# A change to a kernel

A Trainium2 kernel in Tile. Each change is traced through the code before it is run; then its result is given, and at the end why.

## The inputs

From the reference program:

~~~python
D_MODEL = 1024
BATCH = 1
SEQ = 512
DEPTH = 2
N_BRANCH = 3
BRANCH_WIDTH = 512
HG_HEADS = 8
HG_DK = 128
HG_DV = BRANCH_WIDTH // HG_HEADS
HG_FDIM = HG_HEADS * HG_DK
HG_CHUNK = 64
HG_MIN_FORGET = 1e-6
DIL_GROUPS = ((128, 1), (512, 4), (2048, 16))
DIL_HEADS = 8
DIL_HEAD_DIM = BRANCH_WIDTH // DIL_HEADS
ALIBI_MAX_BIAS = 8.0
MASK_VALUE = -1e30
MLA_HEADS = 4
MLA_NOPE = 128
MLA_ROPE = 64
MLA_V = BRANCH_WIDTH // MLA_HEADS
MLA_Q_RANK = 384
MLA_KV_RANK = 256
MLA_Q_BLOCK = 128
ROPE_THETA = 10000.0
LN_EPS = 1e-5
RMS_EPS = 1e-6
DEEPNORM_ALPHA = (2 * DEPTH) ** 0.25
DEEPNORM_BETA = (8 * DEPTH) ** -0.25
N_IN = sum(n for _, n in IN_SPLITS)
kernel_name = 'hybrid_hgrn2_dilated_mla_encoder'
F32 = jnp.float32
_drawn_inputs = setup_inputs
def setup_inputs(seed: int = 0) -> dict:
    key = jax.random.key(seed)
    ks = jax.random.split(key, 16)
    n = jax.random.normal
    L = DEPTH
    return {
        'x': n(ks[0], (BATCH, SEQ, D_MODEL), F32),
        'positions': jnp.broadcast_to(jnp.arange(SEQ, dtype=jnp.int32)[None, :], (BATCH, SEQ)),
        'w_in': n(ks[1], (L, D_MODEL, N_IN), F32) * D_MODEL ** -0.5,
        'b_in': n(ks[2], (L, N_IN), F32) * 0.02,
        'hg_lb_fwd': n(ks[3], (L, HG_FDIM), F32) * 0.5,
        'hg_lb_bwd': n(ks[4], (L, HG_FDIM), F32) * 0.5,
        'hg_norm': 1.0 + 0.01 * n(ks[5], (L, BRANCH_WIDTH), F32),
        'mla_q_norm': 1.0 + 0.01 * n(ks[6], (L, MLA_Q_RANK), F32),
        'mla_kv_norm': 1.0 + 0.01 * n(ks[7], (L, MLA_KV_RANK), F32),
        'w_uq': n(ks[8], (L, MLA_Q_RANK, MLA_HEADS * (MLA_NOPE + MLA_ROPE)), F32) * MLA_Q_RANK ** -0.5,
        'w_ukv': n(ks[9], (L, MLA_KV_RANK, MLA_HEADS * (MLA_NOPE + MLA_V)), F32) * MLA_KV_RANK ** -0.5,
        'w_branch': n(ks[10], (L, N_BRANCH, BRANCH_WIDTH, D_MODEL), F32) * (DEEPNORM_BETA * BRANCH_WIDTH ** -0.5),
        'w_out': n(ks[11], (L, D_MODEL, D_MODEL), F32) * (DEEPNORM_BETA * D_MODEL ** -0.5),
        'ln_g': 1.0 + 0.01 * n(ks[12], (L, D_MODEL), F32),
        'ln_b': 0.01 * n(ks[13], (L, D_MODEL), F32),
    }
def setup_inputs(seed=0):
    import zlib
    import numpy as np
    out = dict(_drawn_inputs(seed))
    spreads = {}
    factors = {'b_in': 8.0,
     'hg_lb_fwd': 8.0,
     'hg_lb_bwd': 8.0,
     'hg_norm': 8.0,
     'mla_q_norm': 8.0,
     'mla_kv_norm': 8.0,
     'w_uq': 8.0,
     'w_ukv': 7.394,
     'ln_g': 4.068,
     'ln_b': 3.873}
    for name, (base, spread) in spreads.items():
        noise = np.random.default_rng([zlib.crc32(name.encode()), seed]).standard_normal(out[name].shape)
        drawn = base * np.exp(spread * noise) if base else spread * noise
        out[name] = jnp.asarray(drawn.astype(out[name].dtype))
    for name, factor in factors.items():
        out[name] = (out[name] * factor).astype(out[name].dtype)
    return out
~~~

## The kernel

This version passes the check below. Parts that the changes do not touch are left out, as marked.

~~~python
from contextlib import ExitStack
import numpy as np
import concourse.bass as bass
import concourse.tile as tile
from concourse import mybir
from concourse._compat import with_exitstack
F32 = mybir.dt.float32
F32R = mybir.dt.float32r
I32 = mybir.dt.int32
U8 = mybir.dt.uint8
AF = mybir.ActivationFunctionType
ALU = mybir.AluOpType
AX = mybir.AxisListType
PSUM = bass.MemoryType.PSUM
DRAM = bass.MemoryType.DRAM
D = 1024
S = 512
DEPTH = 2
KT = D // 128
NT = S // 128
HG_HEADS = 8
DIL_HEADS = 8
MLA_HEADS = 4
ALPHA = float((2 * DEPTH) ** 0.25)
QK_SCALE = float((128 + 64) ** -0.5)
LN_EPS = 1e-5
RMS_EPS = 1e-6
MIN_FORGET = 1e-6
MASKED = 1e30
KEY_SCALE = 2.0 ** -40
BUFS = {"a2": 16, "f2": 8, "acc": 8, "a4": 4, "f4": 6}
C_HQ, C_FF, C_FB, C_HI, C_HG = 0, 1024, 2048, 3072, 3584
C_DQ = (4096, 5632, 7168)
C_DK = (4608, 6144, 7680)
C_DV = (5120, 6656, 8192)
C_DG, C_CQ, C_CKV, C_KR, C_MG, C_MERGE = 8704, 9216, 9600, 9856, 9920, 10432
HG_LEVELS = (8, 16, 32, 64)
PI = float(np.pi)
def bias_col(c):
    return c // 128 if c <= C_KR else 78 + (c - C_MG) // 128
N_BIAS = 106
P_HGN, P_QN, P_KVN = 106, 110, 113
N_PAR = 115
def slopes():
    n = 3 * DIL_HEADS
    return np.asarray(2.0 ** (-8.0 * (np.arange(n) + 1) / n), dtype=np.float32)
def host_tables():
    i = np.arange(128)
    masks = np.zeros((128, len(HG_LEVELS), 128), np.int32)
    for n, m in enumerate(HG_LEVELS):
        a, b = i[:, None], i[None, :]
        masks[:, n, :] = (a // (2 * m) == b // (2 * m)) & (a // m != b // m)
    ident = np.eye(128, dtype=np.float32)
    big = np.float32(MASKED)
    c = np.arange(256)
    rel = np.abs(c[None, :] - 64 - i[:, None])
    mid = np.where(rel <= 64, rel.astype(np.float32), big)
    q3 = np.where(i < 64, 64 + i, i - 64)
    rel = np.abs(i[None, :] - q3[:, None])
    end = np.where(rel <= 64, rel.astype(np.float32), big)
    rel = np.abs(i[None, :] - i[:, None])
    g1 = np.where(rel <= 64, (4 * rel).astype(np.float32), big)
    ratio = 2.0 ** (-8.0 / 3.0)
    g2 = np.where(rel % 4 == 0, (4 * rel * ratio).astype(np.float32), big)
    sl = slopes()
    qs = np.zeros((128, 3, 4), np.float32)
    for g in range(3):
        for hp in range(4):
            for half in range(2):
                ref = sl[(min(g, 1)) * DIL_HEADS + 2 * hp + half]
                qs[64 * half:64 * half + 64, g, hp] = -(64.0 ** -0.5) / ref
    inv = np.float32(1.0) / (10000.0 ** (np.arange(32) / 32)).astype(np.float32)
    inv = np.tile(inv, 4)[:, None]
    consts = np.concatenate(
        [ident, mid, end, g1, g2, qs.reshape(128, 12), inv, np.ones((128, 1), np.float32)], axis=1
    ).astype(np.float32)
    return np.ascontiguousarray(consts), np.ascontiguousarray(masks.reshape(128, -1))
W_BLOCKS = {}
def _w_blocks():
# ... lines 80 to 99 left out
WARM = 2
ROT = ((0, 0, 64), (64, 32, 32), (96, 0, 32))
TM_BIAS = {C_HI: 0, C_DV[0]: 1, C_DV[1]: 2, C_DV[2]: 3}
# ... lines 103 to 105 left out
    blocks = np.empty((DEPTH, len(W_BLOCKS), 128, 1024), f)
# ... lines 107 to 141 left out
        for d, c, wd in ROT:
# ... lines 143 to 151 left out
    consts, masks = host_tables()
# ... lines 153 to 157 left out
N_CONST = 782
def fap(ap, off, dims):
    return bass.AP(ap.tensor, ap.offset + off, [list(ap.ap[0])] + [list(d) for d in dims])
def bcast(ap, dims):
    return bass.AP(ap.tensor, ap.offset, [list(ap.ap[0])] + [list(d) for d in dims])
@with_exitstack
def tile_encoder(ctx: ExitStack, tc: tile.TileContext, x, xt, positions, blocks, wuq, wuh, par_in, brow, lbp,
                 ln_g, ln_b, consts, masks, out):
    nc = tc.nc
    V, A = nc.vector, nc.scalar
    cst = ctx.enter_context(tc.tile_pool(name="cst", bufs=1))
    xp = ctx.enter_context(tc.tile_pool(name="xp", bufs=1))
    wraw = ctx.enter_context(tc.tile_pool(name="wraw", bufs=2))
    wsp = ctx.enter_context(tc.tile_pool(name="wsp", bufs=3))
    t2p = ctx.enter_context(tc.tile_pool(name="t2p", bufs=1))
    t4p = ctx.enter_context(tc.tile_pool(name="t4p", bufs=1))
    t8p = ctx.enter_context(tc.tile_pool(name="t8p", bufs=3))
    sm = ctx.enter_context(tc.tile_pool(name="sm", bufs=2))
    dram = ctx.enter_context(tc.tile_pool(name="dram", bufs=2, space=DRAM))
    ps_mm = ctx.enter_context(tc.tile_pool(name="ps_mm", bufs=4, space=PSUM))
    ps_at = ctx.enter_context(tc.tile_pool(name="ps_at", bufs=3, space=PSUM))
    ps_o = ctx.enter_context(tc.tile_pool(name="ps_o", bufs=1, space=PSUM))
    def t2(name, dt=F32, tag="a2"):
        return t2p.tile([128, 512], dt, tag=tag, bufs=BUFS[tag], name=name)
    def t4(name, dt=F32, tag="f4"):
        return t4p.tile([128, 2, 512], dt, tag=tag, bufs=BUFS[tag], name=name)
    def mm_bank(name):
        return ps_mm.tile([128, 512], F32, tag="mm", name=name)
    def at_bank(name):
        return ps_at.tile([128, 512], F32, tag="at", name=name)
    def o_bank(name):
        return ps_o.tile([128, 512], F32, tag="o", name=name)
    def after(first, *before):
        for b in before:
            tc.add_manual_dep(first.ins, b.ins.name, mybir.DependencyInfo(
                mybir.DependencyClass.Sync, mybir.DependencyReason.DATA), reason="together")
    con = cst.tile([128, N_CONST], F32, name="con")
    mask = cst.tile([128, len(HG_LEVELS) * 128], U8, name="mask")
    ident = con[:, O_ID:O_ID + 128]
    one_col = con[:, O_ONE:O_ONE + 1]
    def split(src, name, dst=None):
        if dst is None:
            dst = (t2(name + "h", F32R), t2(name + "l", F32R))
        hi, lo = dst
        A.copy(hi, src)
        V.tensor_tensor(lo, src, hi.bitcast(F32), ALU.subtract)
        return hi, lo
    def rsqrt(v, n, name):
        ti = sm.tile([128, n], I32, tag=f"rq_i{n}", name=name + "i")
        y = sm.tile([128, n], F32, tag=f"rq_y{n}", name=name + "y")
        t = sm.tile([128, n], F32, tag=f"rq_t{n}", name=name + "t")
        h = sm.tile([128, n], F32, tag=f"rq_h{n}", name=name + "h")
        V.tensor_scalar(ti, v.bitcast(I32), 1, None, ALU.logical_shift_right)
        V.tensor_scalar(y.bitcast(I32), ti, -1.0, 1597463007.0, ALU.mult, ALU.add)
        V.tensor_scalar(h, v, -0.5, None, ALU.mult)
        for _ in range(3):
# ... lines 214 to 217 left out
    def w_split(raw, name, eng=None):
        hi = wsp.tile(list(raw.shape), F32R, tag="whi", name=name + "h")
        lo = wsp.tile(list(raw.shape), F32R, tag="wlo", name=name + "l")
        A.copy(hi, raw)
        (eng or nc.gpsimd).tensor_tensor(lo, raw, hi.bitcast(F32), ALU.subtract)
        return hi, lo
    def w_load(src, shape, name):
        raw = wraw.tile([128] + list(shape), F32, tag="raw", name=name + "r")
        nc.sync.dma_start(fap(raw, 0, [[1, int(np.prod(shape))]]), src)
        return raw
    def w_chunk(l, key, shape, name):
        hgrn = key[0] == "tm" or key[0] == "fm" and key[1] < C_HG
        return w_split(w_load(blocks[l, W_BLOCKS[key]], shape, name), name, V if hgrn else None)
    def w_in_fm(l, c0):
        return w_chunk(l, ("fm", c0), (KT, 128), f"w{l}_{c0}")
    PASSES = ((0, 0), (0, 1), (1, 0))
    def mm3(ps, lhs, rhs, kt, late=False):
        steps = [(a, b, k) for a, b in PASSES for k in range(kt)]
        if late:
            steps.sort(key=lambda t: (t[2], t[1]))
        for n, (a, b, k) in enumerate(steps):
            nc.tensor.matmul(ps, lhs(a, k), rhs(b, k), start=n == 0, stop=n == 3 * kt - 1)
    def fm(xs, name, lhs, kt=KT, late=False):
        ps = mm_bank(name)
        mm3(ps, lhs, lambda b, k: xs[b][k], kt, late)
        return ps
    def tm(chunks, xs, name, residues=False):
        banks = [mm_bank(f"{name}_{tt}") for tt in range(NT)]
        for j, w in enumerate(chunks):
            for tt, ps in enumerate(banks):
                toks = slice(tt, None, 4) if residues else slice(tt * 128, tt * 128 + 128)
                steps = [(a, b, k) for a, b in ((0, 0), (1, 0), (0, 1)) for k in range(2)]
                for n, (a, b, k) in enumerate(steps):
                    nc.tensor.matmul(ps, xs[a][2 * j + k][:, toks], w[b][:, k],
                                     start=j == 0 and n == 0, stop=j == 3 and n == 5)
        return banks
    def rope_tables():
        cos = cst.tile([128, S], F32, name="cos")
        sin = cst.tile([128, S], F32, name="sin")
        krt = cst.tile([128, S], F32, name="krt")
# ... lines 258 to 264 left out
        def rnd(o, i, scale):
            V.tensor_scalar(o, i, scale, magic, ALU.mult, ALU.add)
            V.tensor_scalar(o, o, -magic, None, ALU.add)
        def frac_(o):
            rnd(w, o, 1.0)
            V.tensor_tensor(o, o, w, ALU.subtract)
        first = True
        src = ang
# ... lines 273 to 311 left out
    PI_LO = float(np.nextafter(np.float32(np.pi), np.float32(0)))
    def lower_bounds():
        p = cst.tile([128, 2, 2, 8], F32, name="lbp")
        e = cst.tile([128, 2, 2, 8], F32, name="lbe")
        m = cst.tile([128, 2, 8], F32, name="lbm")
# ... lines 317 to 325 left out
        lb = cst.tile([128, 2, 2, 8], F32, name="lb")
        oml = cst.tile([128, 2, 2, 8], F32, name="oml")
# ... lines 328 to 333 left out
    xh = xp.tile([128, KT, S], F32R, name="xh")
    xl = xp.tile([128, KT, S], F32R, name="xl")
    def xparts():
        return ([xh[:, k] for k in range(KT)], [xl[:, k] for k in range(KT)])
    def transpose_x(src, tt):
        for half in range(2):
            ps = at_bank(f"xps{tt}_{half}")
            for k in range(4):
                kk = 4 * half + k
                nc.tensor.transpose(ps[:, k * 128:k * 128 + 128], src[:, kk * 128:kk * 128 + 128], ident)
            v = ps.rearrange("p (k t) -> p k t", k=4)
            dst = (slice(None), slice(4 * half, 4 * half + 4), slice(tt * 128, tt * 128 + 128))
            A.copy(xh[dst], v)
            V.tensor_tensor(xl[dst], v, xh[dst].bitcast(F32), ALU.subtract)
    zeros = t2("zeros")
    V.memset(zeros, 0.0)
    A.copy(sm.tile([128, 1], F32, tag="nm", name="warm"), zeros[:, 0:1])
    def load_x(k):
        raw = t2(f"x0_{k}")
        nc.sync.dma_start(raw, xt[k])
        split(raw, None, (xh[:, k], xl[:, k]))
    FIRST = (C_HQ, C_FF, C_FB)
    first_raw, first_w = [], []
    for half in range(2):
        ks = slice(4 * half, 4 * half + 4)
        for i, c in enumerate(FIRST):
            if not half:
                first_raw.append(wraw.tile([128, KT, 128], F32, tag="raw", name=f"w0_{c}r") if i else
                                 fap(t4(f"w0_{c}r", tag="a4"), 0, [[128, KT], [1, 128]]))
                first_w.append([wsp.tile([128, KT, 128], F32R, tag=t, name=f"w0_{c}{t}") for t in ("whi", "wlo")])
            raw, (hi, lo) = first_raw[i], first_w[i]
            nc.sync.dma_start(fap(raw[:, ks], 0, [[1, 512]]), blocks[0, W_BLOCKS["fm", c], :, 512 * half:512 * half + 512])
            A.copy(hi[:, ks], raw[:, ks])
            V.tensor_tensor(lo[:, ks], raw[:, ks], hi[:, ks].bitcast(F32), ALU.subtract)
            if not i:
                for k in range(4 * half, 4 * half + 4):
                    load_x(k)
    nc.sync.dma_start(con, consts)
    mask_i = fap(t4("mask_i", I32), 0, [[1, len(HG_LEVELS) * 128]])
    nc.sync.dma_start(mask_i, masks)
    V.tensor_copy(mask, mask_i)
    def layer(l, x_src, need_next):
        X = xparts()
        par = cst.tile([128, N_PAR], F32, tag="par", name=f"par{l}")
        npar = cst.tile([128, N_BIAS], F32, tag="npar", name=f"npar{l}")
        hpar = cst.tile([128, N_BIAS], F32, tag="hpar", name=f"hpar{l}")
# ... lines 380 to 383 left out
        def pb(c):
            return par[:, bias_col(c):bias_col(c) + 1]
        def nb(c):
            return npar[:, bias_col(c):bias_col(c) + 1]
        def hb(c):
            return hpar[:, bias_col(c):bias_col(c) + 1]
        pre = {}
        def start_tiles(cs):
            ws = first_w if l == 0 else [w_in_fm(l, c) for c in cs]
            for c in cs:
                pre[c] = mm_bank(f"st{c}_{l}")
            for n in range(WARM if l == 0 else 0):
                nc.tensor.matmul(pre[cs[0]], zeros[:, :128], zeros, start=n == 0, stop=False)
            for half in range(2):
                for c, w in zip(cs, ws):
                    if l == 0:
                        steps = [(a, b, k) for k in range(4 * half, 4 * half + 4) for a, b in PASSES]
# ... lines 401 to 407 left out
        def in_fm(c0, name):
            if c0 in pre:
                return pre.pop(c0)
            w = w_in_fm(l, c0)
            return fm(X, f"{name}{l}", lambda a, k: w[a][:, k])
        def in_tm(c0, name, residues=False):
            dst = t8p.tile([128, NT, 512], F32, tag="t8", name=f"{name}{l}")
            bb = t2(f"{name}b{l}", tag="f2")
            nc.sync.dma_start(bb, bass.AP(brow.tensor, brow.offset + (4 * l + TM_BIAS[c0]) * 512, [[0, 128], [1, 512]]))
            ch = [w_chunk(l, ("tm", c0, j), (2, 512), f"w{l}_{c0}_{j}") for j in range(4)]
            for tt, ps in enumerate(tm(ch, X, f"{name}{l}", residues=residues)):
                V.tensor_tensor(dst[:, tt], ps, bb, ALU.add)
            return dst
        def silu_tile(c0, name, tanh):
            ps = in_fm(c0, name)
            s = t2(f"{name}s{l}", tag="f2")
            if tanh:
                z = t2(f"{name}z{l}")
                A.activation(s, ps, AF.Tanh, bias=hb(c0), scale=0.5)
                V.tensor_scalar(z, ps, pb(c0), 0.5, ALU.add, ALU.mult)
                V.scalar_tensor_tensor(s, s, 1.0, z, ALU.add, ALU.mult)
            else:
                A.activation(s, ps, AF.Sigmoid, bias=pb(c0))
                V.scalar_tensor_tensor(s, ps, pb(c0), s, ALU.add, ALU.mult)
            return s
        def rms_rstd(sq, width, name):
            ps = at_bank(f"{name}ms{l}")
            for tt in range(NT):
                nc.tensor.matmul(ps[:, tt:tt + 1], sq[:, tt * 128:tt * 128 + 128], one_col,
                                 start=tt == 0, stop=tt == NT - 1, skip_group_check=True)
            ms = sm.tile([128, NT], F32, tag="rms_v", name=f"{name}v{l}")
            V.tensor_scalar(ms, ps[:, :NT], 1.0 / width, RMS_EPS, ALU.mult, ALU.add)
            return rsqrt(ms, NT, f"{name}rs{l}")
        def rms_spread(rs, name):
            pb_ = at_bank(f"{name}rb{l}")
            for tt in range(NT):
                nc.tensor.matmul(pb_[:, tt * 128:tt * 128 + 128], bcast(rs[:, tt:tt + 1], [[0, 128]]), ident,
                                 start=tt == 0, stop=tt == NT - 1, skip_group_check=True)
            return pb_
# ... lines 447 to 459 left out
        def normalized(cs, rs, pcol, name):
            rb = rms_spread(rs, name)
            parts = []
            for i, c in enumerate(cs):
                V.scalar_tensor_tensor(c, c, par[:, pcol + i:pcol + i + 1], rb, ALU.mult, ALU.mult)
                t = t4(f"{name}n{i}_{l}", F32R)
                split(c, None, (t[:, 0], t[:, 1]))
                parts.append(t)
            return [[t[:, a] for t in parts] for a in range(2)]
        def mla_compress():
# ... lines 470 to 478 left out
            ks = cst.tile([128, S], F32R, tag="krs", name=f"krs{l}")
# ... lines 480 to 483 left out
        def mla_rope(cq):
            wr = w_split(w_load(wuq[l], (3, 2, 128), f"uqr{l}"), f"uqr{l}")
            px = [fm(cq, f"x{j}_{l}", lambda a, k, j=j: wr[a][:, k, j], kt=3, late=True)
                  for j in range(2)]
            r, t = t4(f"rq_{l}"), t4(f"rt_{l}", tag="a4")
            V.tensor_tensor(r[:, 0], px[0], cosT, ALU.mult)
            V.tensor_tensor(t[:, 1], px[0], sinT, ALU.mult)
            V.tensor_tensor(t[:, 0], px[1], sinT, ALU.mult)
            V.tensor_tensor(r[:, 1], px[1], cosT, ALU.mult)
            V.tensor_tensor(r[:, 0], r[:, 0], t[:, 0], ALU.subtract)
            V.tensor_tensor(r[:, 1], r[:, 1], t[:, 1], ALU.add)
            return r
        def mla_values(ckv):
            v = t8p.tile([128, NT, 512], F32, tag="t8", name=f"mv{l}")
# ... lines 498 to 522 left out
        def mla_head(h, prep, kr, v, gate):
# ... lines 524 to 526 left out
            for qt in range(NT):
# ... lines 528 to 534 left out
                st = sm.tile([128, 3], F32, tag="mst", name=f"mst{h}{qt}_{l}")
# ... lines 536 to 557 left out
        def hgrn_gates(h):
# ... lines 559 to 562 left out
            V.scalar_tensor_tensor(q, ps, pb(c), q, ALU.add, ALU.mult)
            fr = t4(f"fr{h}_{l}")
            kk = t4(f"kk{h}_{l}")
            for d, c in ((0, C_FF + 128 * h), (1, C_FB + 128 * h)):
                ps = in_fm(c, f"hf{d}{h}")
                f = fr[:, 1 - d]
                A.activation(f, ps, AF.Sigmoid, bias=pb(c))
                A.activation(kk[:, d], ps, AF.Sigmoid, bias=nb(c), scale=-1.0)
                om, lo_ = oml[:, l, d, h:h + 1], lb[:, l, d, h:h + 1]
                A.activation(f, f, AF.Identity, bias=lo_, scale=om)
                A.mul(kk[:, d], kk[:, d], omk[:, l, d, h:h + 1])
            V.tensor_scalar(fr, fr, MIN_FORGET, None, ALU.max)
            return q, fr, kk
        def hgrn_levels(h, g, v):
            q, fr, kk = g
            qq = t4(f"qq{h}_{l}", tag="a4")
            nc.gpsimd.tensor_tensor(qq, bcast(q, [[0, 2], [1, S]]), fr, ALU.mult)
            f2 = t2(f"f2{h}_{l}")
            base, R, foff = fap(fr, 0, [[1, 2 * S]]), S, 0
            a = None
            yield
            m = 1
            while m < 128:
                if m == 4:
                    rc = fap(f2, 0, [[1, 2 * R]])
                    V.reciprocal(rc, fap(base, 0, [[1, 2 * R]]))
                    a, z = t2(f"ha{h}_{l}"), t2(f"hz{h}_{l}")
                    for d, dst in ((0, a), (1, z)):
                        kd, qd = t2(f"hk{d}{h}_{l}"), t2(f"hq{d}{h}_{l}")
                        for t, src, plain in ((kd, kk[:, d], m * d), (qd, qq[:, 1 - d], m - m * d)):
                            scaled = m - plain
                            A.copy(fap(t, plain, [[2 * m, R // 2], [1, m]]),
                                   fap(src, plain, [[2 * m, R // 2], [1, m]]))
                            nc.gpsimd.tensor_tensor(
                                fap(t, scaled, [[2 * m, R // 2], [1, m]]),
                                fap(src, scaled, [[2 * m, R // 2], [1, m]]),
                                fap(rc, R * (1 - d) + scaled // m, [[2, R // 2], [0, m]]), ALU.mult)
                        sc = at_bank(f"hs{h}_{d}_{l}")
                        for w in range(NT):
                            ws = slice(w * 128, w * 128 + 128)
                            nc.tensor.matmul(sc[:, ws], kd[:, ws], qd[:, ws], start=True, stop=True)
                        A.copy(dst, sc)
                        sgn = 1 - 2 * d
                        nc.gpsimd.affine_select(dst, dst, pattern=[[0, NT], [sgn, 128]], compare_op=ALU.is_ge,
                                                fill=0.0, base=0, channel_multiplier=-sgn)
                    V.tensor_tensor(a, a, z, ALU.add)
                elif m > 4:
                    sc = at_bank(f"hs{h}_{m}_{l}")
                    kc = t2(f"kc{h}_{m}_{l}")
                    A.copy(fap(kc, 0, [[2 * m, R // 2], [m, 2], [1, m]]),
                           fap(kk, 0, [[2 * m, R // 2], [S + m, 2], [1, m]]))
                    for w in range(NT):
                        nc.tensor.matmul(sc[:, w * 128:w * 128 + 128], kc[:, w * 128:w * 128 + 128],
                                         fap(qq, w * 128, [[2 * m, 64 // m], [S + m, 2], [1, m]]),
                                         start=True, stop=True)
                    n = HG_LEVELS.index(m)
                    ready = [V.copy_predicated(a, bcast(mask[:, n * 128:n * 128 + 128], [[0, 4], [1, 128]]), sc)]
                dims = [[S + m, 2], [2 * m, R // 2], [1, m]]
                qf = fap(base, 1, [[R - 1, 2], [2, R // 2], [0, m]])
                kf = fap(base, R + 1, [[-(R + 1), 2], [2, R // 2], [0, m]])
                V.tensor_tensor(fap(qq, 0, dims), fap(qq, 0, dims), qf, ALU.mult)
                V.tensor_tensor(fap(kk, 0, dims), fap(kk, 0, dims), kf, ALU.mult)
                dst, foff = (f2, 0) if m == 1 else (fap(fr, 0, [[1, 2 * S]]), foff)
                nf = fap(dst, foff, [[R // 2, 2], [1, R // 2]])
                V.tensor_tensor(nf, fap(base, 0, [[R, 2], [2, R // 2]]), fap(base, 1, [[R, 2], [2, R // 2]]),
                                ALU.mult)
                base, R = dst[:, foff:], R // 2
                foff = 0 if m == 1 else foff + 2 * R
                m *= 2
                yield
            st = at_bank(f"hst{h}_{l}")
            kts = []
            for d, blocks in ((0, (0, 1, 2)), (1, (1, 2, 3))):
                tr = at_bank(f"hkt{h}{d}_{l}")
                for j, b in enumerate(blocks):
                    nc.tensor.transpose(tr[:, j * 128:j * 128 + 128], kk[:, d, b * 128:b * 128 + 128], ident)
                kt_ = t2(f"hkt{h}{d}_{l}")
                A.copy(kt_[:, :384], tr[:, :384])
                kts.append(kt_)
            yield
            n = 0
            for d, blocks in ((0, (0, 1, 2)), (1, (1, 2, 3))):
                for j, b in enumerate(blocks):
                    nc.tensor.matmul(st[:, n * 64:n * 64 + 64], kts[d][:, j * 128:j * 128 + 128],
                                     v[:, b, 64 * h:64 * h + 64], start=n == 0, stop=n == 5, skip_group_check=True)
                    n += 1
            s = t2(f"hS{h}_{l}")
            V.tensor_copy(s[:, 0:64], st[:, 0:64])
            V.tensor_copy(s[:, 320:384], st[:, 320:384])
            for j in (1, 2):
                last = V.scalar_tensor_tensor(s[:, 64 * j:64 * j + 64], s[:, 64 * j - 64:64 * j],
                                              base[:, R + j:R + j + 1], st[:, 64 * j:64 * j + 64], ALU.mult, ALU.add)
            ready.append(last)
            for j in (1, 0):
                c = 192 + 64 * j
                last = V.scalar_tensor_tensor(s[:, c:c + 64], s[:, c + 64:c + 128], base[:, j + 1:j + 2],
                                              st[:, c:c + 64], ALU.mult, ALU.add)
            ready.append(last)
            yield a, s, qq, ready
        def hgrn_pair(hp, parts, v):
            o = o_bank(f"ho{hp}_{l}")
            n = 0
            for w in range(NT):
                ws = slice(w * 128, w * 128 + 128)
                for what in range(3):
                    if (what == 1 and w == 0) or (what == 2 and w == 3):
                        continue
                    for i, (a, s, qq, ready) in enumerate(parts):
                        if what == 0:
                            c = 128 * hp + 64 * i
                            lhs, rhs = v[:, w, c:c + 64], a[:, ws]
                        elif what == 1:
                            lhs, rhs = s[:, 64 * (w - 1):64 * w], qq[:, 1, ws]
                        else:
                            lhs, rhs = s[:, 192 + 64 * w:256 + 64 * w], qq[:, 0, ws]
                        m = nc.tensor.matmul(o[64 * i:64 * i + 64, ws], lhs, rhs, start=n < 2,
                                             stop=w == 3 and what == 1, skip_group_check=True)
                        if n == 0:
                            after(m, *parts[0][3], *parts[1][3])
                        n += 1
            oc = t2(f"hoc{hp}_{l}", tag="acc")
            A.mul(oc, o, 1.0 / KEY_SCALE)
            sq = t2(f"hsq{hp}_{l}", tag="acc")
            A.activation(sq, o, AF.Square, scale=1.0 / KEY_SCALE)
            if hp == 0:
                squares.append(sq)
            else:
                V.tensor_tensor(squares[0], squares[0], sq, ALU.add)
            return oc
        def hgrn_out(os, gates):
            rb = rms_spread(rms_rstd(squares[0], 512, "hg"), "hg")
            res = []
            for hp in range(4):
                y = os[hp]
                V.scalar_tensor_tensor(y, y, par[:, P_HGN + hp:P_HGN + hp + 1], rb, ALU.mult, ALU.mult)
                V.tensor_tensor(y, y, gates[hp], ALU.mult)
                res.append(split(y, f"ya{hp}{l}"))
            return res
# ... lines 701 to 718 left out
        def dil_scores(hp, qk):
            q0, k0, q1, k1, q2, k2 = qk
            sl = slopes()
            stat = sm.tile([128, 2, 2, 4], F32, tag="dst", name=f"dst{hp}_{l}")
            other = sm.tile([128, 2, 2, 4], F32, tag="dso", name=f"dso{hp}_{l}")
# ... lines 724 to 727 left out
            tab_b = con[:, O_G12:O_G12 + 256]
            def biased_min(dst, ps, tab, slope, acc):
                return V.tensor_tensor_reduce(dst, ps, tab, float(slope), 3.0e38, ALU.add, ALU.min, acc)
            pr = [slice(64 * i, 64 * i + 64) for i in range(2)]
            reads = []
            def pair(name, products, minima):
                sc = [at_bank(f"{name}{i}_{l}") for i in range(2)]
                first = products(sc)
                if reads:
                    after(first, reads[-2])
                if len(reads) > 2:
                    after(first, reads[-3])
                for i in range(2):
                    reads.append(minima(i, sc[i]))
            def products_a(jp):
                def go(sc):
                    first = None
                    for j in (2 * jp, 2 * jp + 1):
                        o_ = [t[:, (j % 2) * 256:(j % 2) * 256 + 256] for t in sc]
                        if j < 3:
                            ops = [(slice(0, 128), 256, slice(64 + 128 * j, 192 + 128 * j),
                                    slice(128 * j, 128 * j + 256))]
                        else:
                            ops = [(slice(0, 64), 128, slice(448, 512), slice(384, 512)),
                                   (slice(64, 128), 128, slice(0, 64), slice(0, 128))]
                        for rows, wd, qs, ks in ops:
                            for i in range(2):
                                m = nc.tensor.matmul(o_[i][rows, :wd], q0[pr[i], qs], k0[pr[i], ks], start=True,
                                                     stop=True)
                                first = first or m
                    return first
                return go
            def minima_a(jp):
                def go(i, ps):
                    for j in (2 * jp, 2 * jp + 1):
                        wd = 256 if j < 3 else 128
                        last = biased_min(za[i][:, 256 * j:256 * j + wd],
                                          ps[:, (j % 2) * 256:(j % 2) * 256 + wd], tab_mid if j < 3 else tab_end,
                                          sl[2 * hp + i], stat[:, 0, i, j:j + 1])
                    return last
                return go
            def products_b(rp):
                def go(sc):
                    first = None
                    for r in (2 * rp, 2 * rp + 1):
                        rs = slice(128 * r, 128 * r + 128)
                        for g, (q_, k_) in enumerate(((q1, k1), (q2, k2))):
                            c = (r % 2) * 256 + 128 * g
                            for i in range(2):
                                m = nc.tensor.matmul(sc[i][:, c:c + 128], q_[pr[i], rs], k_[pr[i], rs], start=True,
                                                     stop=True)
                                first = first or m
                    return first
                return go
            def minima_b(rp):
                def go(i, ps):
                    for r in (2 * rp, 2 * rp + 1):
                        last = biased_min(zb[i][:, 256 * r:256 * r + 256],
                                          ps[:, (r % 2) * 256:(r % 2) * 256 + 256], tab_b, sl[8 + 2 * hp + i],
                                          stat[:, 1, i, r:r + 1])
                    return last
                return go
            for jp in range(2):
                pair(f"dsa{hp}{jp}", products_a(jp), minima_a(jp))
            da = dram.tile([576, 2], F32, tag="da", name=f"da{hp}_{l}")
            db = dram.tile([512, 2], F32, tag="db", name=f"db{hp}_{l}")
# ... lines 794 to 802 left out
            return stat, other, za, zb
        def by_residue(buf, src, dst, i):
            nc.sync.dma_start(buf[64:576, i:i + 1].rearrange("(j p) o -> p (j o)", p=128), src[:, 0, i])
            nc.sync.dma_start(dst[16:128, 1, i], buf[64:512, i:i + 1].rearrange("(p r) o -> p (r o)", r=4))
            nc.sync.dma_start(dst[0:16, 1, i], buf[512:576, i:i + 1].rearrange("(p r) o -> p (r o)", r=4))
        def dil_exp(hp, scores, behind):
            stat, other, za, zb = scores
            den = sm.tile([128, 2, 2, 4], F32, tag="dden", name=f"dden{hp}_{l}")
# ... lines 811 to 822 left out
            dd = dram.tile([576, 2], F32, tag="dd", name=f"dd{hp}_{l}")
# ... lines 824 to 826 left out
        def dil_values(hp, exps, vs, gate):
            other, den, za, zb = exps
            o = o_bank(f"do{hp}_{l}")
            n_pv = [0]
            def pv(cols, lhs, rhs, last=False):
                for i in range(2):
                    hs = slice(128 * hp + 64 * i, 128 * hp + 64 * i + 64)
                    m = nc.tensor.matmul(o[64 * i:64 * i + 64, cols], lhs(hs), rhs(i), start=n_pv[0] < 2, stop=last,
                                         skip_group_check=True)
                    if n_pv[0] in (0, 16):
                        after(m, *copies)
                    n_pv[0] += 1
            def transposed(z, pieces, name):
                pts = []
                for i in range(2):
                    tr = at_bank(f"{name}{i}_{l}")
                    for n in pieces:
                        nc.tensor.transpose(tr[:, (n % 4) * 128:(n % 4) * 128 + 128], z[i][:, n * 128:n * 128 + 128],
                                            ident)
                    pt = t2(f"{name}p{i}_{l}")
                    wd = 128 * len(pieces)
                    copies.append((A.copy if i else V.tensor_copy)(pt[:, :wd], tr[:, :wd]))
                    pts.append(pt)
                return pts
# ... lines 851 to 879 left out
        def merge_gate(n, dt_, g=None):
            c = C_MERGE + n * D + 128 * dt_
            ps = in_fm(c, f"mg{n}{dt_}")
            g = t2(f"mg{n}{dt_}_{l}", tag="f2") if g is None else g
            A.activation(g, ps, AF.Tanh, bias=hb(c), scale=0.5)
            V.tensor_scalar(g, g, 0.5, 0.5, ALU.mult, ALU.add)
            return g
        def merge_branch(n, dp, y, gates):
            ys = ([p[0] for p in y], [p[1] for p in y])
            wb = w_chunk(l, ("br", n, dp), (4, 256), f"wb{n}{dp}_{l}")
            for j in range(2):
                dt_, g = 2 * dp + j, gates[j]
                ps = fm(ys, f"br{n}{dt_}_{l}", lambda a, k: wb[a][:, k, 128 * j:128 * j + 128], kt=4, late=True)
                if acc[dt_] is None:
                    acc[dt_] = t2(f"acc{dt_}_{l}", tag="acc")
                    V.tensor_tensor(acc[dt_], g, ps, ALU.mult)
                else:
                    V.tensor_tensor(g, g, ps, ALU.mult)
                    V.tensor_tensor(acc[dt_], acc[dt_], g, ALU.add)
        def merge(n, dp, y, gates=None):
            merge_branch(n, dp, y, gates or [merge_gate(n, 2 * dp + j) for j in range(2)])
        start_tiles(FIRST)
        if l == 0:
            shared["lb"] = lower_bounds()
        lb, oml, omk = shared["lb"]
        G = {0: hgrn_gates(0), 1: hgrn_gates(1)}
# ... lines 906 to 909 left out
        os_, vs, squares = [], [], []
        for hp in range(4):
            both = [hgrn_levels(h, G.pop(h), hv) for h in (2 * hp, 2 * hp + 1)]
            parts = [None]
            while None in parts:
                parts = [next(g) for g in both]
            os_.append(hgrn_pair(hp, parts, hv))
            if hp < 3:
                for h in (2 * hp + 2, 2 * hp + 3):
                    G[h] = hgrn_gates(h)
            if hp < 2:
                vs.append(in_tm(C_DV[hp], f"dv{hp}", residues=hp > 0))
        hg = [silu_tile(C_HG + 128 * i, f"hgg{i}", False) for i in range(4)]
        qk, _ = dil_qk(0)
        ya = hgrn_out(os_, hg)
        vs.append(in_tm(C_DV[2], "dv2", residues=True))
        yb = []
        dg = silu_tile(C_DG, "dg0", True)
        for hp in range(4):
            scores = dil_scores(hp, qk)
            if hp < 3:
                qk, behind = dil_qk(hp + 1)
                dg_next = silu_tile(C_DG + 128 * (hp + 1), f"dg{hp + 1}", True)
            else:
                cq, ckv, kr, behind = mla_compress()
            exps = dil_exp(hp, scores, behind)
            if hp < 2:
                merge(0, 2 * hp, ya)
                merge(0, 2 * hp + 1, ya)
            yb.append(dil_values(hp, exps, vs, dg))
            dg = dg_next
        cq = normalized(*cq, P_QN, "cq")
        ckv = normalized(*ckv, P_KVN, "ckv")
        mgate = {h: silu_tile(C_MG + 128 * h, f"mg{h}", True) for h in range(2)}
        early = [merge_gate(1, j) for j in range(2)]
        rq = mla_rope(cq)
# ... lines 946 to 954 left out
        held = [t8p.tile([128, NT, 512], F32, tag="t8", name=f"mgc{i}_{l}") for i in range(2)]
# ... lines 956 to 960 left out
        ms = ([p[0] for p in mm], [p[1] for p in mm])
        res, stats = [], []
        for tt in range(NT):
# ... lines 964 to 966 left out
            stats.append(sm.tile([128, 4, 6], F32, tag=f"bn{tt}", name=f"bn{tt}_{l}"))
        lng, lnb = t4(f"lng{l}"), t4(f"lnb{l}")
        for t, src in ((lng, ln_g), (lnb, ln_b)):
            nc.sync.dma_start(t, bass.AP(src.tensor, src.offset + l * D, [[0, 128], [512, 2], [1, 512]]))
        wo = []
        for n in range(8):
            name = f"wo{n}_{l}"
            if n < 3:
                big = t8p.tile([128, 2, 2, 512], F32R, tag="t8", name=name)
# ... lines 976 to 993 left out
        x_next = dram.tile([S, D], F32, tag="xn", bufs=1, name=f"xn{l}") if need_next else None
        def residual(tt, cb, prod):
            r = res[tt].rearrange("p a b -> p (a b)")[:, 256 * cb:256 * cb + 256]
            V.scalar_tensor_tensor(r, r, ALPHA, prod, ALU.mult, ALU.add)
            V.bn_stats(stats[tt][:, cb], r)
        def norm(tts):
            n = len(tts)
            mv_ = sm.tile([128, n, 2], F32, tag=f"mv{n}", name=f"mv{tts[0]}_{l}")
            for j, tt in enumerate(tts):
                V.bn_aggr(mv_[:, j], stats[tt])
            ve = sm.tile([128, n], F32, tag=f"ve{n}", name=f"ve{tts[0]}_{l}")
            V.tensor_scalar(ve, mv_[:, :, 1], LN_EPS, None, ALU.add)
            rs = rsqrt(ve, n, f"lnr{tts[0]}_{l}")
            for j, tt in enumerate(tts):
                r = res[tt].rearrange("p a b -> p (a b)")
                tail = tt == NT - 1
                for c in (slice(0, 512), slice(512, 1024)) if tail else (slice(0, 1024),):
                    gain = lng.rearrange("p a b -> p (a b)")[:, c]
                    if tail and c.start == 0:
                        nm = sm.tile([128, 1], F32, tag="nm", name=f"nm{tt}_{l}")
# ... lines 1014 to 1022 left out
                if x_next is not None:
                    transpose_x(r, tt)
                    nc.sync.dma_start(x_next[tt * 128:tt * 128 + 128, :], r)
        def product(ps, tt, half, kps, cols=slice(0, 512)):
            steps = [(kp, a, b, k) for kp in kps for a, b in ((0, 0), (1, 0), (0, 1)) for k in range(2)]
            for kp, a, b, k in steps:
                nc.tensor.matmul(ps, ms[a][2 * kp + k][:, tt * 128:tt * 128 + 128], wo[4 * half + kp][b][k][:, cols],
                                 start=(kp, a, b, k) == (0, 0, 0, 0), stop=(kp, a, b, k) == (3, 0, 1, 1))
# ... lines 1031 to 1050 left out
    src = x
    for l in range(DEPTH):
        src = layer(l, src, l + 1 < DEPTH)
_OUTS = [((1, 512, 1024), 'float32')]
def kernel(**inputs):
# ... lines 1056 to 1062 left out
    for name, a in laid_out(**inputs).items():
        a = _np.ascontiguousarray(a)
        arrays[f"in_{name}_dram"] = a
        args.append(nc.dram_tensor(f"in_{name}_dram", a.shape, _mybir.dt.from_np(a.dtype), kind="ExternalInput").ap())
    for i, (shape, dtype) in enumerate(_OUTS):
        dt = _mybir.dt.from_np(_np.dtype(dtype))
        args.append(nc.dram_tensor(f"out_{i}_dram", shape, dt, kind="ExternalOutput").ap())
# ... lines 1070 to 1075 left out
~~~

## The check

Each version is built for the chip and then run in the instruction-level simulator with its race detector on. The run must end, and the outputs must be finite and agree with the reference within bounds. A version can fail by a data race, a semaphore race, a deadlock, NaN or inf, wrong values, a read of memory that it has not written, or a refusal by the build. The simulator fills memory that was never written with NaN and refuses most reads of bytes that still belong to an earlier tile. Tile gives a tile its slot at its first write; tiles of one tag take their slots in the order in which the code first writes them, while other ready work may be reordered; a deadlock over slots is found when the kernel is built.

## Change 1, to the kernel above

~~~diff
--- before.py
+++ after.py
@@ -34,8 +34,9 @@
 C_DK = (4608, 6144, 7680)
 C_DV = (5120, 6656, 8192)
 C_DG, C_CQ, C_CKV, C_KR, C_MG, C_MERGE = 8704, 9216, 9600, 9856, 9920, 10432
-HG_LEVELS = (8, 16, 32, 64)
+HG_MASKS = ((8,), (16,), (32, 64))
 PI = float(np.pi)
+HALVES = [(slice(64 * i, 64 * i + 64), slice(c + 64 * i, c + 64 * i + 64)) for c in range(0, S, 128) for i in range(2)]
 def bias_col(c):
     return c // 128 if c <= C_KR else 78 + (c - C_MG) // 128
 N_BIAS = 106
@@ -46,10 +47,11 @@
     return np.asarray(2.0 ** (-8.0 * (np.arange(n) + 1) / n), dtype=np.float32)
 def host_tables():
     i = np.arange(128)
-    masks = np.zeros((128, len(HG_LEVELS), 128), np.int32)
-    for n, m in enumerate(HG_LEVELS):
+    masks = np.zeros((128, len(HG_MASKS), 128), np.int32)
+    for n, ms in enumerate(HG_MASKS):
         a, b = i[:, None], i[None, :]
-        masks[:, n, :] = (a // (2 * m) == b // (2 * m)) & (a // m != b // m)
+        for m in ms:
+            masks[:, n, :] |= (a // (2 * m) == b // (2 * m)) & (a // m != b // m)
     ident = np.eye(128, dtype=np.float32)
     big = np.float32(MASKED)
     c = np.arange(256)
@@ -192,7 +194,7 @@
             tc.add_manual_dep(first.ins, b.ins.name, mybir.DependencyInfo(
                 mybir.DependencyClass.Sync, mybir.DependencyReason.DATA), reason="together")
     con = cst.tile([128, N_CONST], F32, name="con")
-    mask = cst.tile([128, len(HG_LEVELS) * 128], U8, name="mask")
+    mask = cst.tile([128, len(HG_MASKS) * 128], U8, name="mask")
     ident = con[:, O_ID:O_ID + 128]
     one_col = con[:, O_ONE:O_ONE + 1]
     def split(src, name, dst=None):
@@ -369,7 +371,7 @@
                 for k in range(4 * half, 4 * half + 4):
                     load_x(k)
     nc.sync.dma_start(con, consts)
-    mask_i = fap(t4("mask_i", I32), 0, [[1, len(HG_LEVELS) * 128]])
+    mask_i = fap(t4("mask_i", I32), 0, [[1, len(HG_MASKS) * 128]])
     nc.sync.dma_start(mask_i, masks)
     V.tensor_copy(mask, mask_i)
     def layer(l, x_src, need_next):
@@ -587,36 +589,63 @@
                     rc = fap(f2, 0, [[1, 2 * R]])
                     V.reciprocal(rc, fap(base, 0, [[1, 2 * R]]))
                     a, z = t2(f"ha{h}_{l}"), t2(f"hz{h}_{l}")
-                    for d, dst in ((0, a), (1, z)):
+                    kds, qds, made = [], [], []
+                    for d in range(2):
                         kd, qd = t2(f"hk{d}{h}_{l}"), t2(f"hq{d}{h}_{l}")
                         for t, src, plain in ((kd, kk[:, d], m * d), (qd, qq[:, 1 - d], m - m * d)):
                             scaled = m - plain
-                            A.copy(fap(t, plain, [[2 * m, R // 2], [1, m]]),
-                                   fap(src, plain, [[2 * m, R // 2], [1, m]]))
-                            nc.gpsimd.tensor_tensor(
+                            made.append(A.copy(fap(t, plain, [[2 * m, R // 2], [1, m]]),
+                                               fap(src, plain, [[2 * m, R // 2], [1, m]])))
+                            made.append(nc.gpsimd.tensor_tensor(
                                 fap(t, scaled, [[2 * m, R // 2], [1, m]]),
                                 fap(src, scaled, [[2 * m, R // 2], [1, m]]),
-                                fap(rc, R * (1 - d) + scaled // m, [[2, R // 2], [0, m]]), ALU.mult)
-                        sc = at_bank(f"hs{h}_{d}_{l}")
-                        for w in range(NT):
-                            ws = slice(w * 128, w * 128 + 128)
-                            nc.tensor.matmul(sc[:, ws], kd[:, ws], qd[:, ws], start=True, stop=True)
-                        A.copy(dst, sc)
+                                fap(rc, R * (1 - d) + scaled // m, [[2, R // 2], [0, m]]), ALU.mult))
+                        kds.append(kd)
+                        qds.append(qd)
+                    sc, c = at_bank(f"hs{h}_{l}"), t2(f"hc{h}_{l}")
+                    first = None
+                    for d in range(2):
+                        for n, (rows, at) in enumerate(HALVES):
+                            mat = nc.tensor.matmul(sc[rows, 256 * d + 64 * (n // 2):256 * d + 64 * (n // 2) + 64],
+                                                   kds[d][:, at], qds[d][:, at], start=True, stop=True)
+                            first = first or mat
+                    after(first, *made)
+                    A.copy(c, sc)
+                    for d, dst in ((0, a), (1, z)):
                         sgn = 1 - 2 * d
-                        nc.gpsimd.affine_select(dst, dst, pattern=[[0, NT], [sgn, 128]], compare_op=ALU.is_ge,
-                                                fill=0.0, base=0, channel_multiplier=-sgn)
+                        for i in range(2):
+                            nc.gpsimd.affine_select(fap(dst, 64 * i, [[128, NT], [1, 64]]),
+                                                    fap(c, 256 * d, [[64, NT], [1, 64]]),
+                                                    pattern=[[0, NT], [sgn, 64]], compare_op=ALU.is_ge, fill=0.0,
+                                                    base=64 * i * sgn, channel_multiplier=-sgn)
                     V.tensor_tensor(a, a, z, ALU.add)
                 elif m > 4:
-                    sc = at_bank(f"hs{h}_{m}_{l}")
+                    if m < 64:
+                        sc = at_bank(f"hs{h}_{m}_{l}")
                     kc = t2(f"kc{h}_{m}_{l}")
-                    A.copy(fap(kc, 0, [[2 * m, R // 2], [m, 2], [1, m]]),
-                           fap(kk, 0, [[2 * m, R // 2], [S + m, 2], [1, m]]))
-                    for w in range(NT):
-                        nc.tensor.matmul(sc[:, w * 128:w * 128 + 128], kc[:, w * 128:w * 128 + 128],
-                                         fap(qq, w * 128, [[2 * m, 64 // m], [S + m, 2], [1, m]]),
-                                         start=True, stop=True)
-                    n = HG_LEVELS.index(m)
-                    ready = [V.copy_predicated(a, bcast(mask[:, n * 128:n * 128 + 128], [[0, 4], [1, 128]]), sc)]
+                    made = A.copy(fap(kc, 0, [[2 * m, R // 2], [m, 2], [1, m]]),
+                                  fap(kk, 0, [[2 * m, R // 2], [S + m, 2], [1, m]]))
+                    def products(m=m, sc=sc, kc=kc):
+                        first = None
+                        for n, (rows, at) in enumerate(HALVES):
+                            if m < 64:
+                                to, rhs = at, fap(qq, at.start, [[2 * m, 32 // m], [S + m, 2], [1, m]])
+                            else:
+                                c = at.start + 64 * (1 - 2 * (n % 2))
+                                to = slice(c, c + 64)
+                                rhs = qq[:, 1 - n % 2, to]
+                            mat = nc.tensor.matmul(sc[rows, to], kc[:, at], rhs, start=True, stop=True)
+                            first = first or mat
+                        return first
+                    yield [made], products
+                    if m != 32:
+                        n = [m in ms for ms in HG_MASKS].index(True)
+                        for cols in [slice(0, 128)] if m == 64 else [slice(0, 64), slice(64, 128)]:
+                            rows, wd = slice(0, 128) if m == 64 else cols, cols.stop - cols.start
+                            mk = mask[rows, n * 128 + cols.start:n * 128 + cols.stop]
+                            ready = [V.copy_predicated(fap(a[rows], cols.start, [[128, NT], [1, wd]]),
+                                                       bcast(mk, [[0, NT], [1, wd]]),
+                                                       fap(sc[rows], cols.start, [[128, NT], [1, wd]]))]
                 dims = [[S + m, 2], [2 * m, R // 2], [1, m]]
                 qf = fap(base, 1, [[R - 1, 2], [2, R // 2], [0, m]])
                 kf = fap(base, R + 1, [[-(R + 1), 2], [2, R // 2], [0, m]])
@@ -637,15 +666,21 @@
                 for j, b in enumerate(blocks):
                     nc.tensor.transpose(tr[:, j * 128:j * 128 + 128], kk[:, d, b * 128:b * 128 + 128], ident)
                 kt_ = t2(f"hkt{h}{d}_{l}")
-                A.copy(kt_[:, :384], tr[:, :384])
+                made = A.copy(kt_[:, :384], tr[:, :384])
                 kts.append(kt_)
-            yield
-            n = 0
-            for d, blocks in ((0, (0, 1, 2)), (1, (1, 2, 3))):
-                for j, b in enumerate(blocks):
-                    nc.tensor.matmul(st[:, n * 64:n * 64 + 64], kts[d][:, j * 128:j * 128 + 128],
-                                     v[:, b, 64 * h:64 * h + 64], start=n == 0, stop=n == 5, skip_group_check=True)
-                    n += 1
+            def states():
+                first, n = None, 0
+                for d, blocks in ((0, (0, 1, 2)), (1, (1, 2, 3))):
+                    for j, b in enumerate(blocks):
+                        for i in range(2):
+                            c = j * 128 + 64 * i
+                            mat = nc.tensor.matmul(st[64 * i:64 * i + 64, n * 64:n * 64 + 64], kts[d][:, c:c + 64],
+                                                   v[:, b, 64 * h:64 * h + 64], start=n == 0, stop=n == 5,
+                                                   skip_group_check=True)
+                            first = first or mat
+                        n += 1
+                return first
+            yield [made], states
             s = t2(f"hS{h}_{l}")
             V.tensor_copy(s[:, 0:64], st[:, 0:64])
             V.tensor_copy(s[:, 320:384], st[:, 320:384])
@@ -910,9 +945,14 @@
         os_, vs, squares = [], [], []
         for hp in range(4):
             both = [hgrn_levels(h, G.pop(h), hv) for h in (2 * hp, 2 * hp + 1)]
-            parts = [None]
-            while None in parts:
+            while True:
                 parts = [next(g) for g in both]
+                if parts[0] is None:
+                    continue
+                if len(parts[0]) > 2:
+                    break
+                firsts = [go() for _, go in parts]
+                after(firsts[0], *parts[0][0], *parts[1][0])
             os_.append(hgrn_pair(hp, parts, hv))
             if hp < 3:
                 for h in (2 * hp + 2, 2 * hp + 3):
~~~

### Trace

1. Hunks in order.
- `HG_MASKS` replaces `HG_LEVELS`; `HALVES` holds 8 pairs (rows 0:64 or 64:128, columns c+64i).
- `host_tables`: three masks, the third is the m=32 mask OR the m=64 mask.
- `mask` and `mask_i` shrink to 384 columns.
- m=4: one "at" bank `hs` instead of two, 16 matmuls of 64×64, new a2 tile `c`, four `affine_select` into `a` and `z`.
- m>4: matmuls move into `products`, handed out by a yield; m=64 reuses the m=32 bank; the predicated copy is skipped at m=32 and split at 8 and 16.
- State matmuls move into `states`, split into 64-row halves.
- The driver runs both heads' closures and adds `after(firsts[0], ...)`.

2. Driver protocol. A bare `yield` gives None and `continue`. `[made], products` has length 2 and is run. `a, s, qq, ready` has length 4 and breaks. Both generators have the same yield sequence. `go()` runs before the generator resumes, so the matmuls read `qq` ahead of the in-place `V.tensor_tensor(fap(qq, 0, dims), ...)` in trace order, as before. `m`, `sc`, `kc` are bound as defaults, and the `c` inside `products` and `states` is local.

3. m=4 values. The matmul for d, n writes `sc[rows, 256d + 64(n//2) ...]`: n=0 gives rows 0:64, columns 0:64; n=3, d=0 gives rows 64:128, columns 64:128; n=7, d=1 gives rows 64:128, columns 448:512. The 16 blocks cover the whole bank, so `A.copy(c, sc)` reads written bytes only. Partition p of `c` holds key p against the queries of its own half. The select for half i writes columns 128w+64i+j of `dst`, and its test is `sgn*(64i + j - p) >= 0`, the old test on column 64i+j. For i=0,1 all 512 columns of `a` and `z` are written; `c` is SBUF, legal for GpSimd. In the off-diagonal halves (d=0, p<64, i=1) the test passes and a finite wrong value lands. Is it overwritten? The m=64 part of mask 2 is true exactly where `a // 64 != b // 64`, so the last `copy_predicated` replaces those entries. `hgrn_pair` reads `a` only afterwards.

4. m=8, 16. `rhs` dims `[[2m, 32//m], [S+m, 2], [1, m]]` give 4·2·8 = 64 and 2·2·16 = 64 columns, from `at.start`, a multiple of 2m. Only diagonal halves are written, and the copies read `sc[0:64]` columns 0:64 and `sc[64:128]` columns 64:128 per window: the same blocks. `mk`, `a` and `sc` start on the same partition. The masks lie inside blocks of 2m ≤ 32, so nothing is lost.

5. m=32, 64. At 32 the diagonal halves are written. At 64, even n gives `to = at.start+64`, `qq[:, 1, to]`; odd n gives `at.start-64`, `qq[:, 0, to]`. The old pattern took columns 0:64 from `qq[0]` and 64:128 from offset `S + m`, which is `qq[1]`; the two agree. The Trainium skill, "PSUM — Partial Sum Buffer", states that a first matmul clears written-bits, not data, so the m=32 blocks survive `start=True` at m=64. The final copy reads all four quadrant blocks, each written. The mask index is 2.

6. `states`. `start=n == 0` holds for both i at n=0; these cover partitions 0:64 and 64:128, so each clears its own quadrants. n=1..5 use disjoint columns and overwrite. Output partitions 0 and 64 are column tiles, not row tiles, with K=128 throughout.

7. "at" slots, bufs=3. At m=4 each head holds one bank, freed by `A.copy(c, sc)`. At m=8..64 two banks are live, head A's and head B's. Does `after(firsts[0], madeA, madeB)` tie A's bank to something that waits for it? madeB is the `kc` copy, which needs an a2 slot and `kk`, no bank. At the tail `st` gets its slot at first write, now in `states`, after `trA0, trA1, trB0, trB1`. Each `tr` is freed by its `A.copy`, which needs only an a2 slot. Then `stA` and `stB` take two of three. For hp=0, `v` is `hv`, built before the loop, from "mm" banks. No cycle over banks appears.

8. a2 slots, bufs=16. At m=4 per head: q (tag in left-out lines, freed after `qq` is made), `f2`, `a`, `z`, four kd/qd, `c`. `after(first, *made)` makes all four kd/qd live together: head A needs f2, four operands, then c, a, z = 8 at most. The first-write order is f2A, f2B, kd/qd A, cA, aA, zA, kd/qd B, cB, aB, zB. When cA needs its slot, only earlier a2 tiles hold slots: f2A, f2B and four operands. At zB the worst case is two f2, aA, four operands, cB, aB, zB = 10, since cA, zA and A's operands release without later tiles. In the tail the count is f2 ×2, a ×2, kt ×4, s ×2 = 10. Other holders: `zeros` only until the warm-up matmuls of layer 0 have read it, next heads' q if a2; `bb` is f2. The outputs `oc` use "acc". The total stays under 16. `c` is written before `a`, which changes nothing here.

9. Manual edges. `after(firsts[0], ...)` is added after both closures are traced; its sources are Activation copies traced earlier than `firsts[0]`, so the edge points backwards in trace order. `made` in the tail is the d=1 copy; the d=0 copy is covered by the data dependency through `kts[0]`. At m=4 the GpSimd products and Activation copies in `made` precede `first` and depend on no matmul of that bank.

10. `ready`. At m=8 and 16 it is overwritten and keeps the last copy; at m=64 there is one copy, `cols = slice(0, 128)`, so `ready` is that instruction, as `hgrn_pair` expects. At m=32 it is not read.

11. Neighbours. Four `affine_select` on GpSimd write disjoint columns or tiles and read `c`, written by ScalarE. The two copies at m=8 are consecutive VectorE instructions, one on partitions 0:64 and one on 64:128; each has its SBUF operands in one start quadrant, so the hang pattern in the Trainium skill, "VectorE: DVE Perf Modes", is not formed. Both copies follow all eight matmuls of their bank in trace order, and Tile tracks the bank. `mask_i` is 384 int32, inside the t4 tile, and the host table gives 384 columns through `reshape(128, -1)`; the lines of `laid_out` are left out.

12. Weighing. No fault was followed to a failure. The riskiest access is the m=64 `copy_predicated` reading the bank filled over two levels; the `if m < 64` line keeps the same `sc`, and the eight `to` slices fill the remaining blocks. That copy also removes the wrong values left by the m=4 selects. The forecast is a pass, with residual risk in slot counts that touch left-out tags.

Verdict before the run: it passes the check (chance of passing: 77 in 100).

### Result

The version passed the check. It also gave the right result on a Trainium2 chip.

## Why change 1 passed

A near version read memory that it had not written, or went out of bounds:

~~~text
RuntimeError: Attempt to read data for psum tensor hs0_0_0_609 (id: 11) accessed memory that's partially uninitialized
~~~

From that version to this one:

~~~diff
--- before.py
+++ after.py
@@ -603,17 +603,20 @@
                         kds.append(kd)
                         qds.append(qd)
-                    banks = [at_bank(f"hs{h}_{d}_{l}") for d in range(2)]
+                    sc, c = at_bank(f"hs{h}_{l}"), t2(f"hc{h}_{l}")
                     first = None
                     for d in range(2):
-                        for rows, at in HALVES:
-                            mat = nc.tensor.matmul(banks[d][rows, at], kds[d][:, at], qds[d][:, at], start=True,
-                                                   stop=True)
+                        for n, (rows, at) in enumerate(HALVES):
+                            mat = nc.tensor.matmul(sc[rows, 256 * d + 64 * (n // 2):256 * d + 64 * (n // 2) + 64],
+                                                   kds[d][:, at], qds[d][:, at], start=True, stop=True)
                             first = first or mat
                     after(first, *made)
+                    A.copy(c, sc)
                     for d, dst in ((0, a), (1, z)):
-                        A.copy(dst, banks[d])
                         sgn = 1 - 2 * d
-                        nc.gpsimd.affine_select(dst, dst, pattern=[[0, NT], [sgn, 128]], compare_op=ALU.is_ge,
-                                                fill=0.0, base=0, channel_multiplier=-sgn)
+                        for i in range(2):
+                            nc.gpsimd.affine_select(fap(dst, 64 * i, [[128, NT], [1, 64]]),
+                                                    fap(c, 256 * d, [[64, NT], [1, 64]]),
+                                                    pattern=[[0, NT], [sgn, 64]], compare_op=ALU.is_ge, fill=0.0,
+                                                    base=64 * i * sgn, channel_multiplier=-sgn)
                     V.tensor_tensor(a, a, z, ALU.add)
                 elif m > 4:
@@ -638,5 +641,10 @@
                     if m != 32:
                         n = [m in ms for ms in HG_MASKS].index(True)
-                        ready = [V.copy_predicated(a, bcast(mask[:, n * 128:n * 128 + 128], [[0, 4], [1, 128]]), sc)]
+                        for cols in [slice(0, 128)] if m == 64 else [slice(0, 64), slice(64, 128)]:
+                            rows, wd = slice(0, 128) if m == 64 else cols, cols.stop - cols.start
+                            mk = mask[rows, n * 128 + cols.start:n * 128 + cols.stop]
+                            ready = [V.copy_predicated(fap(a[rows], cols.start, [[128, NT], [1, wd]]),
+                                                       bcast(mk, [[0, NT], [1, wd]]),
+                                                       fap(sc[rows], cols.start, [[128, NT], [1, wd]]))]
                 dims = [[S + m, 2], [2 * m, R // 2], [1, m]]
                 qf = fap(base, 1, [[R - 1, 2], [2, R // 2], [0, m]])
~~~

The change shrinks the score matmuls to the 64×64 blocks of `HALVES`, so every reader of a score bank has to stay inside what was written. The near version did not. `nc.tensor.matmul(banks[d][rows, at], ...)` fills 8 blocks of 64×64, half of a [128, 512] bank, and `A.copy(dst, banks[d])` reads all of it. The message names `hs0_0_0_609`, which fits `hs{h}_{d}_{l}` with head 0, d=0, layer 0; the reader is likely that copy.

The passing version packs both directions into one bank at column `256 * d + 64 * (n // 2)`: 16 blocks of 64×64 are 128×512, so `A.copy(c, sc)` reads written bytes only. In the kernel before the change the same whole-bank copy was safe because each `sc[:, ws]` matmul wrote all 128 rows.

The near version's `copy_predicated(a, ..., sc)` names the whole bank at m=8 and 16 as well, likely a second refusal (not run). The passing version splits it by `cols` and `rows`. At m=64 the whole-bank read holds because `if m < 64` keeps the m=32 bank.

The rule comes from the message: a PSUM read must cover only bytes its tile has written. On a chip the stale values would likely be zeroed or overwritten through mask 2 (not run).

The trace in hindsight. Step 3 decided it: "The 16 blocks cover the whole bank" is the very access that the near version got wrong. Step 4 closed the split copies at m=8 and 16, and step 5 the shared m=32/64 bank. No step's conclusion was found false, but step 8 counts `f2` ×2 in the tail: `f2` is last read through `rc` at m=4, so that count is two too high, on the safe side. Step 12 ranked the m=64 read as riskiest; the near run shows the m=4 copy was met first. Step 8 rested on the left-out tag of q and on which other a2 tiles are live; step 7 took `hv` from left-out lines; step 11 left `laid_out` unseen. The pass settles those: no cycle over slots, and the 384-column mask arrives as expected.

To carry over. When matmuls are narrowed to sub-blocks of a PSUM bank, add up the blocks written under that tile's name and compare them with the full access pattern of every reader. Check predicated copies the same way, by the region they name rather than by the mask.
